# A change to a kernel

A Trainium2 kernel in raw Bass. Each change is traced through the code before it is run; then its result is given, and at the end why.

## The inputs

From the reference program:

~~~python
D_MODEL = 1024
BATCH = 1
SEQ = 512
DEPTH = 1
N_META = 16
FOURIER_GROUPS = 4
FOURIER_GROUP_DIM = 128
FOURIER_WIDTH = FOURIER_GROUPS * FOURIER_GROUP_DIM
CONV_HEADS = 8
CONV_HEAD_DIM = 64
CONV_WIDTH = CONV_HEADS * CONV_HEAD_DIM
CONV_TAPS = 3
N_BRANCHES = 2
D_FF = 2816
RMS_EPS = 1e-6
IN_COLS = FOURIER_WIDTH + 3 * CONV_WIDTH + N_BRANCHES * D_MODEL
DILATED_PATTERNS = ((128, 1), (512, 4), (2048, 16))
N_GROUPS = len(DILATED_PATTERNS)
HEADS_PER_GROUP = 4
N_HEADS_A = N_GROUPS * HEADS_PER_GROUP
HEAD_DIM = 128
QKV_WIDTH = N_HEADS_A * HEAD_DIM
ATTN_OUT = HEADS_PER_GROUP * HEAD_DIM
CONV_DIM = D_MODEL
CONV_WIDTH_2 = 31
FFN_CONV_WIDTH = 3
N_BUCKETS = 32
MAX_DISTANCE = 2048
IN_WIDTH = 3 * QKV_WIDTH + 2 * CONV_DIM + 2 * D_MODEL
LN_EPS = 1e-5
NEG_INF = -1e30
_drawn_inputs = setup_inputs
def setup_inputs(seed=0):
    out = dict(first_inputs(seed))
    for name, value in second_inputs(seed + 1).items():
        if name != "x":
            out[name + "_2"] = value
    return out
def setup_inputs(seed=0):
    import zlib
    import numpy as np
    out = dict(_drawn_inputs(seed))
    spreads = {}
    factors = {'b_gates': 8.0,
     'conv_b_mix': 7.19,
     'g_mix_post': 3.018,
     'g_ffn_pre': 2.872,
     'conv_b_ffn': 5.981,
     'g_ffn_post': 14.79,
     'b_gate_2': 38.48,
     'conv_ln_b_2': 55.926,
     'ffn_conv_b_2': 23.197,
     'rel_bias_2': 3.258,
     'conv_dw_b_2': 31.187,
     'conv_ln_g_2': 23.206,
     'norm_mix_pre_2': 4.672,
     'norm_mix_post_2': 17.342,
     'norm_ffn_pre_2': 4.257,
     'norm_ffn_post_2': 19.8}
    for name, (base, spread) in spreads.items():
        noise = np.random.default_rng([zlib.crc32(name.encode()), seed]).standard_normal(out[name].shape)
        drawn = base * np.exp(spread * noise) if base else spread * noise
        out[name] = __import__('jax').numpy.asarray(drawn.astype(out[name].dtype))
    for name, factor in factors.items():
        out[name] = (out[name] * factor).astype(out[name].dtype)
    return out
~~~

## The kernel

This version passes the check below. Parts that the changes do not touch are left out, as marked.

~~~python
from contextlib import ExitStack
import numpy as np
import concourse.bass as bass
from concourse import mybir
P = 128
D = 1024
KD = D // P
SEQ = 512
N_META = 16
L1 = N_META + SEQ
CUT = 12
N1 = L1 - CUT
H1 = N1 // 2
FW = 512
KF = FW // P
D_FF = 2816
KFF = D_FF // P
HALF1 = L1 // 2
ROWS = 89
RT = 3
HEADS = 4
GROUPS = ((128, 1), (512, 4), (2048, 16))
NG = len(GROUPS)
QB = SEQ // P
TAPS = 31
BUCKETS = 32
MAX_DISTANCE = 2048
RMS_EPS = 1e-6
LN_EPS = 1e-5
NEG_INF = -1e30
SCALE = float(P) ** -0.5
PIECE = KD * P
PHASES = (
    ("u", 4, 4, 0), ("c", 4, 4, 0), ("v", 4, 4, 0), ("b", 4, 4, 0), ("gates1", 16, 16, 0),
    ("branches1", 8, 16, 16), ("out1", 8, 8, 0), ("up1", 44, 44, 0), ("down1", 24, 8, 0),
    ("glu", 16, 16, 0), ("heads", 52, 52, 0),
    ("attnout", 4, 8, 8), ("pw", 8, 8, 8), ("out2", 8, 8, 0), ("up2", 44, 44, 0), ("down2", 24, 8, 0),
)
C0, T0, G0 = {}, {}, {}
_c = _t = _g = 0
for _name, _dc, _dt, _dg in PHASES:
    C0[_name], T0[_name], G0[_name] = _c, _t, _g
    _c, _t, _g = _c + _dc, _t + _dt, _g + _dg
CHUNKS = _c
VECS = (("g_mix_pre", 8), ("b_gates", 16), ("conv_w_mix", 12), ("conv_b_mix", 4), ("g_mix_post", 8),
        ("g_ffn_pre", 8), ("conv_w_ffn", 132), ("conv_b_ffn", 44), ("g_ffn_post", 8),
        ("norm_mix_pre_2", 8), ("b_gate_2", 16), ("conv_dw_w_2", 248), ("conv_dw_b_2", 8),
        ("conv_ln_g_2", 8), ("conv_ln_b_2", 8), ("norm_mix_post_2", 8), ("norm_ffn_pre_2", 8),
        ("ffn_conv_w_2", 132), ("ffn_conv_b_2", 44), ("norm_ffn_post_2", 8))
VCOL = {}
_n = 0
for _name, _w in VECS:
    VCOL[_name] = _n
    _n += _w
NV = _n
READY = {}
_n = 0
for _name, _w in (("h1", 8), ("yb", 4), ("yf", 4), ("merged", 8), ("h1f", 16), ("f1", KFF), ("x2", 16), ("h2", 8),
                  ("attn", HEADS), ("silu", 8), ("mixed", 8), ("h2f", 16), ("f2", KFF)):
    _n += _w
    READY[_name] = _n
SQ = {}
_n = 0
for _name, _w in (("post1", 12), ("post1f", 10), ("ln", 8), ("post2", 12), ("post2f", 10)):
    SQ[_name] = _n
    _n += _w
SQP = {name: KD * n for n, name in enumerate(("pre1", "pre1f", "pre2", "pre2f"))}
CUT_AT = {"pre1": 0, "pre1f": 8, "pre2": 24, "pre2f": 40}
UPDATE_AT = {"post1": 0, "post1f": 16, "post2": 32, "post2f": 48}
HALF_TILES = {"post1": (4, 5, 6, 7), "post1f": (6, 7), "post2": (4, 5, 6, 7), "post2f": (6, 7)}
HALF_AT = {"post1": 0, "post1f": 4, "post2": 6, "post2f": 10}
REMOVED_AFTER = {4: {-1: 0, 1: 1, 3: 2, 5: 3}, 2: {-1: 0, 5: 1}}
ADDED_AFTER = {4: {-1: 0, 2: 1, 3: 2, 5: 3}, 2: {-1: 0, 5: 1}}
NORMS = {"pre1": (L1 // 6, 6), "post1": (N1 // 6, 3), "pre1f": (N1 // 6, 6), "post1f": (P, 2), "pre2": (P, QB),
         "ln": (P, QB), "post2": (P, 2), "pre2f": (P, QB), "post2f": (P, 2)}
NTH = {}
for _name in NORMS:
    for _h in (0, 1) if _name.startswith("post") else (None,):
        NTH[_name, _h] = len(NTH) + 1
SLOTS = 9 * HEADS + 16
PER = 9
R = 4
TILE_BANKS = (0, 2, 3)
LR = SEQ // R
NAT_AT = (3 * 256, 0, 256, 512)
RES_AT = 3 * 256 + P
PROBS_W = RES_AT + R * 256
TURNS = (((0, 0), (0, 1)), ((0, 2), (0, 3)), ((1, 0), (1, 1)), ((1, 2), (1, 3)))
def head_at(n, offset):
# ... lines 90 to 99 stand in the diff
CENTRED_AT = {MEAN_AT - 1: (0, 1), MEAN_AT: (2, 3, 4), MEAN_AT + 1: (5, 6, 7)}
LN_AT = MEAN_AT + 4
assert LN_AT + 4 < SLOTS
MEAN_BANK = 1
TAIL_POOL = 3
BIAS_W = 384
STAT = 4
SUMS_AT = 496
SLOTS_W = 4
PAIRS_OF = {"u": (0, 3, 1, 0), "up1": (0, 3, 1, 0, 3, 1, 2, 0, 3, 1, 0, 1),
            "glu": (0, 1, 2, 3, 5, 6, 7, 4), "up2": (0, 1, 2, 3, 5, 6, 7, 4)}
KEPT = {"up1": 2, "glu": 3, "up2": 5}
BY_ACT = {"u": 3, "up1": 3, "glu": 0, "up2": 0}
def two_block_kernel(nc, x_in, w_in, vec_in, dftc_in, dftp_in, onehot_in, rel_in, out):
    F32, F32R = mybir.dt.float32, mybir.dt.float32r
    ALU = mybir.AluOpType
    ACT = mybir.ActivationFunctionType
    AX = mybir.AxisListType
    ds = bass.ds
    with ExitStack() as ctx:
        def sem(name):
            return ctx.enter_context(nc.semaphore(name))
        at = [(nc.sbuf_base + 511) // 512 * 512]
        def put(name, shape, dt=F32, offset=None):
            size = int(np.prod(shape[1:])) * 4
            if offset is None:
                offset = at[0]
                at[0] += (size + 31) // 32 * 32
            assert offset + size <= nc.sbuf_usable_end, (name, offset + size)
            return nc.alloc_sbuf_tensor_at(name, list(shape), dt, offset=offset)
        raw_at = at[0]
        raw = put("raw", [P, SLOTS_W, PIECE])
        wlo = put("wlo", [P, SLOTS_W, PIECE], F32R, offset=raw_at)
        whi = put("whi", [P, SLOTS_W, PIECE], F32R)
        x_at = at[0]
        xh = put("xh", [P, KD, L1], F32R)
        xl = put("xl", [P, KD, L1], F32R)
        res = put("res", [P, KD, L1])
        vecs = put("vecs", [P, NV])
        ones = put("ones", [P, P])
        ident = put("ident", [P, P])
        sq = put("sq", [P, 2, L1])
        acc = put("acc", [P, L1])
        rstd = put("rstd", [P, L1])
        tmp = put("tmp", [P, 2, L1])
        work_at = at[0]
        work = put("work", [P, 4, L1])
        stage = put("stage", [P, 2, 544])
        small = put("small", [P, 16])
        zero_r = put("zero_r", [P, P], F32R)
        peaks = put("peaks", [P, 8])
        head_stats = put("head_stats", [P, 2, 8, 2])
        heads_m, heads_l = head_stats[:, :, :, 0], head_stats[:, :, :, 1]
        lowest = put("lowest", [P, 8])
        shares = put("shares", [P, 2, 8])
        weights = put("weights", [P, 2, 8])
        factor = put("factor", [P, 2, 8])
        roots = put("roots", [P, 2, 8])
        inv = put("inv", [P, 2, 8], F32R)
        ident_r = put("ident_r", [P, P], F32R)
        big = (at[0] + 511) // 512 * 512
        gates1 = put("gates1", [P, 16, N1], offset=big)
        o = big + 16 * N1 * 4
        b_at = o
        b_g = put("b_g", [P, KF, N1], offset=o)
        o += KF * N1 * 4
        cin1 = put("cin1", [P, KF, N1 + 2], offset=o)
        o += KF * (N1 + 2) * 4
        ut_at = o
        ut = put("ut", [P, KF, L1], offset=o)
        o += KF * L1 * 4
        folded = put("folded", [P, 2, KF, RT * ROWS], offset=o)
        o += 2 * KF * RT * ROWS * 4
        pa_at = o
        pa = put("pa", [P, 2, RT, 256], offset=o)
        o += max(NG * BIAS_W, 2 * RT * 256) * 4
        dft_at = o
        dftp = put("dftp", [P, RT, 2, HALF1], offset=o)
        o = (o + RT * 2 * HALF1 * 4 + 511) // 512 * 512
        ybh = put("ybh", [P, KF, N1], F32R, offset=o)
        ybl = put("ybl", [P, KF, N1], F32R, offset=o + KF * N1 * 4)
        yfh = put("yfh", [P, KF, N1], F32R, offset=x_at)
        yfl = put("yfl", [P, KF, N1], F32R, offset=x_at + KF * N1 * 4)
# ... lines 183 to 199 left out
        cin2 = put("cin2", [P, KD, TAPS - 1 + SEQ], offset=o)
        mix2 = put("mix2", [P, KD, SEQ], offset=o)
        sl = put("sl", [P, KD, TAPS - 1 + SEQ], F32R, offset=o)
        o = (o + KD * (TAPS - 1 + SEQ) * 4 + 511) // 512 * 512
# ... lines 204 to 213 left out
        ps = ctx.enter_context(nc.psum_tensor("ps", [P, 8, 512], F32))
# ... lines 215 to 235 left out
        sums_ready = sem("sums_ready")
# ... lines 237 to 273 left out
        pt_ready = sem("pt_ready")
        pv_done = sem("pv_done")
# ... lines 276 to 289 left out
        def stat(name, h=None):
            w, blocks = NORMS[name]
            if h is not None:
# ... lines 293 to 296 left out
        def turn_blocks(t):
            out, at_ = [], 0
            for kind, i in TURNS[t]:
# ... lines 300 to 304 left out
                for n, (g, kb, src) in enumerate(pairs):
                    out.append((kind, i, g, kb, src, at_, n == 0, n == len(pairs) - 1))
# ... lines 307 to 395 left out
        def _(pe):
# ... lines 397 to 413 left out
            def product(pair, slot, w_at, kts, k0, operand, spans, start, stop, middle=None):
                for k in range(kts):
                    if middle is not None and k == kts // 2:
# ... lines 417 to 565 left out
            def sum_channels(name, h=None):
                w, blocks = NORMS[name]
                bank, first = (STAT, 0) if h is None else (STAT + h, h * blocks)
                if name in SQP:
                    pe.wait_ge(sqp_used, SQP[name] + KD)
                elif h is None:
# ... lines 572 to 579 left out
            def spread_inverse(name, h=None):
                w, blocks = NORMS[name]
                pe.wait_ge(inv_ready, NTH[name, h])
                for b in range(blocks):
                    bank, at_ = (STAT + h, b * w) if h is not None else \
# ... lines 585 to 713 left out
            def mid_tile(n):
                for t in range(4):
                    j = head_at(n, 6 + t)
                    if j is not None:
                        turn_probs(j, t)
                if n == MEAN_AT + 3:
                    sum_channels("ln")
                if n == MEAN_AT + 4:
                    spread_inverse("ln")
            for n in range(SLOTS):
                for t in range(4):
                    j = head_at(n, 7 + t)
                    if j is not None:
                        weigh_values(j, t)
                if head_at(n, 1) is not None:
                    nat_scores(head_at(n, 1))
                if head_at(n, 2) is not None:
                    res_scores(head_at(n, 2))
                if n < 9 * HEADS and n % 9 in (3, 4, 5):
                    turn_values(n // 9, n % 9 - 3)
                if n == MEAN_AT:
# ... lines 735 to 748 left out
        def _(act):
# ... lines 750 to 787 left out
            def after_squares(name, phase, func):
                root(name)
                if func is not None:
# ... lines 791 to 915 left out
            rows_out(0)
            act.preload_act_table(ACT.Sigmoid)
            with act.Fori(0, 4) as it:
                for s in range(4):
                    w_to_hi("gates1", it, s + 3)
                    act.wait_ge(tile_read, it * 4 + (T0["gates1"] + s + 1))
                    dst = gates1[:, ds(it * 4 + s, 1), :].rearrange("p a n -> p (a n)")
                    act.activation(dst, stage[:, s % 2, 0:N1], ACT.Sigmoid, bias=vec("b_gates", it * 4 + s)) \
                       .then_inc(gate_used, 1)
            for g in range(KF):
                if g + 1 < KF:
                    rows_out(g + 1)
                act.wait_ge(dft_done, g + 1)
                act.activation(tmp[:, g % 2, 0:HALF1], ps[:, 2 * (g % 2), 0:HALF1], ACT.Copy).then_inc(dft_even, 1)
            act.wait_ge(gate_used, 18)
            with act.Fori(0, 2) as it:
                for s in range(4):
                    piece_used("branches1", it * 4 + s)
                    for a in range(2):
                        staged("branches1", it * 8 + (2 * s + a), a, tile_psum(2 - 2 * (s % 2) + a, True),
                               halves(stage[:, a, 0:N1]))
                    w_to_hi("branches1", it, s + 3)
            act.preload_act_table(ACT.Sqrt)
            out_halves("out1", "post1", mix1, "g_mix_post")
            cut_by_halves("post1", "pre1f", "up1", ACT.Gelu_apprx_tanh, "g_ffn_pre", CUT,
                          lambda i: second_out_half("out1", "post1", mix1, "g_mix_post", i),
                          lambda k: xh[:, k, CUT:L1])
            ffn("up1", "down1")
            cut_by_halves("post1f", "pre2", "glu", ACT.Sigmoid, "norm_mix_pre_2", N_META,
                          lambda i: second_down_half("down1", i), lambda k: x2h[:, k, :])
            for it in range(KD):
                if it > 1:
                    w_to_hi("glu", 0, 2 * it + 3)
                act.wait_ge(h_ready, it + 1)
                act.activation(xh2[:, it, :], tmp[:, 0, 0:SEQ], ACT.Copy).then_inc(h_hi, 1)
                if it > 1:
                    w_to_hi("glu", 0, 2 * it + 4)
                act.wait_ge(tile_read, T0["glu"] + 2 * it + 2)
                act.activation(stage[:, 0, 2:2 + SEQ], stage[:, 0, 2:2 + SEQ], ACT.Sigmoid).then_inc(gate_used, 1)
            def conv_out(m):
                act.wait_ge(taps_done, m + 1)
                act.activation(cin2[:, m, 0:SEQ], work[:, m % 2, 0:SEQ], ACT.Identity,
                               bias=vec("conv_dw_b_2", m)).then_inc(conv_ready, 1)
            def exps(j, kind):
                act.wait_ge(max_ready, 2 * j + kind + 1)
                for i in range(QB):
                    src = RES_AT + 256 * i if kind else NAT_AT[i]
                    width = 256 if kind or i else P
                    c = 4 * kind + i
                    act.activation(probs[:, src:src + width], probs[:, src:src + width], ACT.Exp,
                                   bias=heads_m[:, 0, c:c + 1], accum_out=heads_l[:, 0, c:c + 1]) \
                       .then_inc(exp_ready, 1)
            def exp_shares(j):
                act.wait_ge(shift_ready, j + 1)
                act.activation(shares[:, :, :], shares[:, :, :], ACT.Exp).then_inc(shares_ready, 1)
            def normalised(j, kind):
                act.wait_ge(factor_ready, j + 1)
                for i in range(QB):
                    src = RES_AT + 256 * i if kind else NAT_AT[i]
                    width = 256 if kind or i else P
                    c = 4 * kind + i
                    ins = act.activation(probs[:, src:src + width], probs[:, src:src + width], ACT.Identity,
                                         scale=factor[:, 0, c:c + 1])
                ins.then_inc(probs_ready, 1)
            def turned_probs(j, t):
                width = P * len(turn_blocks(t))
                act.wait_ge(probs_turned, 4 * j + t + 1)
                if 4 * j + t >= 2:
                    act.wait_ge(pv_done, 4 * j + t - 1)
                act.activation(pt[:, t % 2, 0:width], ps[:, 4 + t % 2, 0:width], ACT.Copy).then_inc(pt_ready, 1)
            def attention_hi(j):
                act.wait_ge(pv_done, 4 * (j + 1))
                act.activation(ath[:, j, :], ps[:, 7, :], ACT.Copy).then_inc(attn_hi, 1)
            def silu(m):
                act.wait_ge(ln_ready, m + 1)
                act.activation(cin2[:, m, 0:SEQ], cin2[:, m, 0:SEQ], ACT.Silu,
                               bias=vec("conv_ln_b_2", m)).then_inc(silu_ready, 1)
            for n in range(SLOTS):
                if n < 9 * HEADS and n % 9 in (3, 4, 5):
                    j, g = n // 9, n % 9 - 3
# ... lines 996 to 1003 stand in the diff
                    keep_rstd("ln")
                piece_used("heads", n)
                if n < 9 * HEADS and n % NG:
                    act.activation(qkv[n // 9 % 2][:, n % 9, :].rearrange("p (r l) -> p r l", r=R),
                                   tile_psum(TILE_BANKS[n % 3], False).rearrange("p (l r) -> p r l", r=R), ACT.Identity) \
                       .then_inc(tile_read, 1)
                elif n < 9 * HEADS:
                    act.activation(qkv[n // 9 % 2][:, n % 9, :], tile_psum(TILE_BANKS[n % 3], False), ACT.Identity) \
                       .then_inc(tile_read, 1)
                else:
                    t = n - 9 * HEADS
                    act.activation(gates2[:, t, :], tile_psum(TILE_BANKS[n % 3], False), ACT.Sigmoid,
# ... lines 1016 to 1021 stand in the diff
                    exps(head_at(n, 0), 0)
                if head_at(n, 1) is not None:
                    j = head_at(n, 1)
                    exps(j, 1)
                if head_at(n, 3) is not None:
                    exp_shares(head_at(n, 3))
                if head_at(n, 4) is not None:
                    normalised(head_at(n, 4), 0)
                if head_at(n, 5) is not None:
                    normalised(head_at(n, 5), 1)
                for t in range(4):
                    if head_at(n, 5 + t) is not None:
                        turned_probs(head_at(n, 5 + t), t)
                for m in CENTRED_AT.get(n, ()):
                    act.wait_ge(centred, m + 1)
                    square(SQ["ln"] + m, cin2[:, m, 0:SEQ], sq[:, m % 2, 0:SEQ])
                if LN_AT <= n < LN_AT + 4:
                    for m in range(2 * (n - LN_AT), 2 * (n - LN_AT) + 2):
                        silu(m)
            for n in range(4):
                piece_used("attnout", n)
                for a in range(2):
                    staged("attnout", 2 * n + a, a, tile_psum(2 * (n % 2) + a, False), stage[:, a, 2:2 + SEQ])
                w_to_hi("attnout", 0, n + 3)
            for n in range(KD):
                piece_used("pw", n)
                staged("pw", n, n % 2, tile_psum(n % 4, False), stage[:, n % 2, 2:2 + SEQ])
                w_to_hi("pw", 0, n + 3)
            act.preload_act_table(ACT.Sqrt)
            out_halves("out2", "post2", mix2, "norm_mix_post_2")
            cut_by_halves("post2", "pre2f", "up2", ACT.Gelu_apprx_tanh, "norm_ffn_pre_2", N_META,
                          lambda i: second_out_half("out2", "post2", mix2, "norm_mix_post_2", i),
                          lambda k: xh2[:, k, :])
            ffn("up2", "down2")
            root("post2f", 0)
            second_down_half("down2", 0)
            second_down_half("down2", 1)
            root("post2f", 1)
        @block.vector
        def _(dve):
            steps = [0, 0]
            def step(instruction):
                instruction.then_inc(vstep, 1)
                steps[1] += 1
            def after_step():
                dve.wait_ge(vstep, steps[0] + steps[1])
            def loop(turns, per, body, first=0):
                total = steps[0] + steps[1]
                with dve.Fori(first, turns) as it:
                    steps[0], steps[1] = it * per + (total - first * per), 0
                    body(it)
                    assert steps[1] == per, (steps[1], per)
                steps[0], steps[1] = total + (turns - first) * per, 0
            def w_to_lo(phase, turn, n):
                slot = n % SLOTS_W
                dve.wait_ge(w_hi, turn * SLOTS_W + (C0[phase] + n + 1))
                dve.tensor_tensor(wlo[:, slot, :], raw[:, slot, :], whi[:, slot, :].bitcast(F32),
                                  ALU.subtract).then_inc(w_split, 1)
            def start_sum(width):
                step(dve.memset(acc[:, 0:width], 0.0))
                after_step()
            def add_squares(n, width, slot):
                dve.wait_ge(sq_ready, n + 1)
                dve.wait_ge(sq_used, n + 2)
                dve.tensor_tensor(acc[:, 0:width], acc[:, 0:width], sq[:, slot, 0:width], ALU.add) \
                   .then_inc(sq_used, 1)
            def add_half(post, i, h):
                tiles = HALF_TILES[post]
                n = SQ[post] + tiles[0] + len(tiles) * h + i
                w = NORMS[post][0] * NORMS[post][1]
                dve.wait_ge(sq_ready, n + 1)
                dve.wait_ge(sq_used, n + 2)
                dve.tensor_tensor(acc[:, h * w:(h + 1) * w], acc[:, h * w:(h + 1) * w], sq[:, n % 2, 0:w], ALU.add) \
                   .then_inc(sq_used, 1)
            def inverse(name, h=None):
                w, blocks = NORMS[name]
                dve.wait_ge(root_ready, NTH[name, h])
                step(dve.reciprocal(roots[0:w, 1, 0:blocks], roots[0:w, 0, 0:blocks]))
                after_step()
                step(dve.tensor_copy(inv[0:w, 0, 0:blocks], roots[0:w, 1, 0:blocks]))
# ... lines 1102 to 1362 left out
            step(dve.memset(cin2[:, :, 0:TAPS - 1], 0.0))
            dve.wait_ge(rstd_ready, 3)
            def tap(n):
                m, t = n // TAPS, n % TAPS
# ... lines 1367 to 1376 left out
                if t == TAPS - 1:
# ... lines 1378 to 1382 left out
            def glu(it):
                row = cin2[:, ds(it, 1), TAPS - 1:TAPS - 1 + SEQ].rearrange("p a n -> p (a n)")
# ... lines 1385 to 1396 left out
                t0 = (it - TAPS_FROM) * sum(TAPS_A_GLU)
                if it >= TAPS_FROM:
# ... lines 1399 to 1403 left out
                if it >= TAPS_FROM:
# ... lines 1405 to 1411 left out
            def peak(c0, c1, at_, first):
                step(dve.tensor_reduce(peaks[:, c0:c1], probs[:, at_:at_ + 256 * (c1 - c0)]
                                       .rearrange("p (i c) -> p i c", c=256) if first is None else
# ... lines 1415 to 1479 left out
            for n in range(SLOTS):
                t = TAPS_TO[n]
                if head_at(n, 4) is not None:
                    for t in range(TAPS_TO[n], min(TAPS_TO[n] + 2, TAPS_TO[n + 1])):
                        tap(t)
                    t = min(TAPS_TO[n] + 2, TAPS_TO[n + 1])
                    share_factors(head_at(n, 4))
                waits = any(head_at(n, off) is not None for off in (0, 1, 9))
                before_lo = TAPS_TO[n + 1] if waits else (TAPS_TO[n] + TAPS_TO[n + 1]) // 2
# ... lines 1489 to 1491 left out
                if head_at(n, 9) is not None:
                    attention_lo(head_at(n, 9))
                if head_at(n, 0) is not None:
                    nat_biased(head_at(n, 0))
                if head_at(n, 1) is not None:
                    res_biased(head_at(n, 1))
                if head_at(n, 3) is not None:
                    shift(head_at(n, 3))
                for tt in range(max(t, before_lo), TAPS_TO[n + 1]):
                    tap(tt)
                if n in CONV_AT:
                    m = CONV_AT[n]
# ... lines 1504 to 1510 left out
                if n == MEAN_AT - 1:
# ... lines 1512 to 1516 left out
                if n == MEAN_AT + 2:
# ... lines 1518 to 1641 left out
~~~

## The check

Each version is built for the chip and then run in the instruction-level simulator with its race detector on. The run must end, and the outputs must be finite and agree with the reference within bounds. A version can fail by a data race, a semaphore race, a deadlock, NaN or inf, wrong values, a read of memory that it has not written, or a refusal by the build. The simulator fills memory that was never written with NaN and refuses most reads of bytes that still belong to an earlier tile.

## Change 1, to the kernel above

~~~diff
--- before.py
+++ after.py
@@ -90,10 +90,11 @@
     j, off = (n - offset) // PER - 1, (n - offset) % PER
     return j if off == 0 and 0 <= j < HEADS else None
 TAPS_A_GLU = (2, 3)
-TAPS_FROM = 4
+TAPS_FROM = 2
 TAPS_TO = [(KD - TAPS_FROM) * sum(TAPS_A_GLU)]
 for _s in range(SLOTS):
-    TAPS_TO.append(min(TAPS_TO[-1] + (6 if _s < 23 else 5), TAPS * KD))
+    _taps = 4 if head_at(_s, 0) is not None or head_at(_s, 1) is not None else 6
+    TAPS_TO.append(min(TAPS_TO[-1] + _taps, TAPS * KD))
 CONV_AT = {min(n for n in range(SLOTS) if TAPS_TO[n] >= TAPS * (m + 1)): m for m in range(KD)}
 assert list(CONV_AT.values()) == list(range(KD))
 MEAN_AT = max(CONV_AT) + 2
@@ -996,8 +997,6 @@
                     act.wait_ge(v_turned, NG * j + g + 1)
                     act.activation(qkv[j % 2][:, g, :], ps[:, 1, :], ACT.Copy) \
                        .then_inc(v_back, 1)
-                if n in CONV_AT:
-                    conv_out(CONV_AT[n])
                 if n == MEAN_AT + 3:
                     root("ln", None, 3)
                 if n == MEAN_AT + 4:
@@ -1016,6 +1015,8 @@
                                    bias=vec("b_gate_2", t)) \
                        .then_inc(tile_read, 1)
                 w_to_hi("heads", 0, n + 3)
+                if n in CONV_AT:
+                    conv_out(CONV_AT[n])
                 if head_at(n, 9) is not None:
                     attention_hi(head_at(n, 9))
                 if head_at(n, 0) is not None:
~~~

### Trace

1. The hunks.
 - Hunk 1: `TAPS_FROM` goes from 4 to 2, and the per-slot tap budget goes from 6/5 to 4 or 6. This moves `TAPS_TO`, `CONV_AT`, `MEAN_AT`, `CENTRED_AT` and `LN_AT`. The work touched is on `cin2`, `work`, `sq`, bank 1 (`MEAN_BANK`) and bank 4 (`STAT`).
 - Hunk 2: `conv_out(CONV_AT[n])` leaves its place before `piece_used("heads", n)`.
 - Hunk 3: the same call returns after `w_to_hi("heads", 0, n + 3)`. It waits on `taps_done` and increments `conv_ready`.

2. The new table. `TAPS_TO[0]` = (8-2)*5 = 30. `head_at(s,0)` holds at s = 9, 18, 27, 36 and `head_at(s,1)` at 10, 19, 28, 37, so these eight slots add 4 and the others 6. Values: [1]=36, [6]=66, [12]=98, [17]=128, [23]=160, [28]=188, [34]=222, [38]=242, [39]=248. `CONV_AT` has keys 1, 6, 12, 17, 23, 28, 34, 39 for m = 0..7. They are distinct and in order, so the first assert holds. `MEAN_AT` = 41 and `LN_AT` = 45, and 49 < 52 holds. The old budget reached 248 at n = 41, giving `MEAN_AT` 43 and `LN_AT` 47.

3. Do the earlier glu taps read unwritten rows? With `t0 = (it - TAPS_FROM) * sum(TAPS_A_GLU)`, it=2 starts at tap 0 and it=7 ends at tap 29, all below 31, so m=0 only. Row 0 was issued at it=0 on the same engine, and the zero columns precede the loop. The statements inside `glu` and `tap` are left out, so sharing of `work` there is not decidable here.

4. Can the moved `conv_out` form a cycle? At n=39 the eighth group's taps end before vector slot 39, because `TAPS_TO[39]` = 248. The scalar engine now reads tile 39 and splits piece 42 first. The split of piece 42 precedes vector's conversion, and the vector's `if n in CONV_AT` block comes at the end of its slot. Nothing printed makes tile 39 wait on `conv_ready` 8. The move delays one increment and closes no printed cycle.

5. Which banks do the earlier LayerNorm steps meet? For j=3, `head_at(n, off)` means n = 36 + off. The tensor engine's `mid_tile` runs `turn_probs(3, t)` at n = 42, 43, 44, 45, and the scalar engine copies `ps[:, 4 + t % 2, 0:width]` in its own slots 41 to 44. Turns 0 and 2 use bank 4; turns 1 and 3 use bank 5. `sum_channels("ln")` has `h is None`, hence `(STAT, 0)`, bank 4, at slot `MEAN_AT + 3` = 44.

6. Slot 44 by hand. `mid_tile(44)` calls `turn_probs(3, 2)`, which fills bank 4 and brings `probs_turned` to 15. The very next call is `sum_channels("ln")`, which writes bank 4. The copy by `turned_probs(3, 2)` waits for `probs_turned` 4*3+2+1 = 15, so it can begin only after those transposes, exactly when the sums are issued.

7. Does a wait hold the sums back until that copy? Readiness of the copy is `pt_ready` 15, which the consumer `weigh_values(3, 2)` would need; that call is at n = 36+7+2 = 45. In slot 44 only `weigh_values(3, 1)` has been issued. Squares for m=5..7 are made in scalar slot 42, before the copy of turn 2 in slot 43, so a wait on the squares' sums does not cover the copy. The body of `sum_channels` is partly left out, but its printed wait styles concern squares. Under the old table the sums came at slot 46, after `weigh_values(3, 2)` at 45, which separated them.

8. Consequence. The Trainium skill's PSUM page says a tensor-engine write and a scalar-engine read in one bank and quadrant at once is a collision, even at disjoint columns. If turn 2 is 512 wide, column 496 (`SUMS_AT`) is overwritten as well.

9. Remaining places. `spread_inverse("ln")` moves to slot 45, beside `turn_probs(3, 3)` in bank 5; its bank expression is left out. The mean at slot 41 uses bank 1, whose last printed use is the value turns at slot 32 (n < 36).

10. Forecast: asserts and build hold, and no printed cycle appears. The leading fault is in slot 44: bank 4 written by the channel sums while the scalar copy of turn 2 reads it with no ordering. The race detector should report it before any value is compared.

Verdict before the run: it fails with a data race (chance of passing: 10 in 100).

### Result

The version failed with a data race.

~~~text
PsumBankConflict: PSUM bank conflict (core 0): Activation READ(ps) and the earlier PE WRITE(ps) both use PSUM bank 4, partitions 0-31, and nothing orders them: the earlier instruction is PE instruction #6945 and engine Activation is only synchronized with PE instructions through #6941.
Prior Instruction I-5581 :  PE Matmult out=[dt.float32@ps_set+2547:[[4096, 128], [1, 1]]] in=[dt.float32@ones_56_set:[[128, 128], [1, 1]], dt.float32@acc_59_set+384:[[528, 128], [1, 128]]] start_tensor_calc=True stop_tensor_calc=True tile_size=(128, 128) tile_position=(0, 0)  update:S[sums_ready]++1
Current Instruction I-8641 : ACT Activation wait:S[pv_done]>=13 out=[dt.float32@pt_110_set:[[1024, 128], [1, 512]]] in=[dt.float32@ps_set+2048:[[4096, 128], [1, 512]], 0, 1, 0] func=ActivationFunctionType.Copy  update:S[pt_ready]++1
~~~

## Trying a fix

Steps 6 and 7: `PE instruction #6945` writes `ps_set+2547`, bank 4 column 499, the fourth sum; I-8641 is the 512-wide copy of turn 2. The sums need `pt_ready` 15. Step 9's `spread_inverse` stands beside turn 3, which is in bank 5; its own bank expression is left out, so it is made to wait for 16 as a precaution.

~~~diff
--- before.py
+++ after.py
@@ -719,6 +719,8 @@
                         turn_probs(j, t)
                 if n == MEAN_AT + 3:
+                    pe.wait_ge(pt_ready, 4 * HEADS - 1)
                     sum_channels("ln")
                 if n == MEAN_AT + 4:
+                    pe.wait_ge(pt_ready, 4 * HEADS)
                     spread_inverse("ln")
             for n in range(SLOTS):
~~~

Both waits follow the transposes that their copies need. Those copies stand in scalar slots 43 and 44, and also need `pv_done` 13 and 14, issued before the waits, so no printed cycle closes. `root("ln", None, 3)` follows the copy of turn 2. The main risk is a left-out vector step: an inverse placed behind `attention_lo(3)` would deadlock, and shared `work` rows in the earlier taps could race. Chance of passing: 77 in 100.

The patched version passed the check.

The run confirms that the patched version orders what the check tests; it was not run on a chip. The wait for `pt_ready` 15 cures the reported fault and keeps every line of the change. It gives up the overlap of the channel sums with the copy of turn 2. The wait for 16 rests on the left-out bank of `spread_inverse` and was not tested alone, so its need is not proven.

## Why change 1 failed

The deciding rule is in the message and on the Trainium skill's PSUM page: two engines must not be unordered in one bank and quadrant. Before the change the sums stood in slot 46, behind `weigh_values(3, 2)` in slot 45. That call likely waits for `pt_ready` 15; its body is left out.

By that page a run on a chip could go wrong: if the two accesses overlap in time, the chip raises a collision error and the reads mostly return wrong data; columns 496 to 499 could also be overwritten before the copy.

The trace in hindsight. The forecast of the trace was right. Steps 5 to 7 decided it and hold; the table in step 2 also recounts correctly, as do the old `MEAN_AT` 43 and `LN_AT` 47.

Step 8's doubt, "If turn 2 is 512 wide", is settled by the message's `[1, 512]` operand. Step 7 rested on the left-out bodies of `sum_channels` and `weigh_values`; the message confirms that no unseen wait covered the copy. The pass of the patched version shows that the earlier taps of step 3 and the moved `conv_out` of step 4 bring no fault that the check finds. The bank of `spread_inverse` in step 9 stays undecided, because the patched version orders that step as well.

To carry over. When a schedule constant derived from a table moves a PSUM step to another slot, list what the other engines read or write in the same bank and quadrant around the new slot, and find the waits that order each of those accesses with the moved step.
